# A change to a kernel

A Trainium2 kernel in raw Bass. Each change is traced through the code before it is run; then its result is given, and at the end why.

## The inputs

From the reference program:

~~~python
D_MODEL = 1024
BATCH = 1
SEQ = 512
DEPTH = 1
GLA_HEADS = 4
GLA_DK = 128
GLA_DV = 256
GLA_GATE_RANK = 16
GLA_TAU = 16.0
GLA_CHUNK = 64
NSA_HEADS = 8
NSA_GROUPS = 2
NSA_REP = NSA_HEADS // NSA_GROUPS
NSA_DH = 64
NSA_CMP_LEN = 32
NSA_CMP_STRIDE = 16
NSA_SLC_LEN = 64
NSA_N_SEL = 16
NSA_WINDOW = 512
NSA_Q_BLOCK = 128
D_FF = 2816
RMS_EPS = 1e-6
NEG = -1e30
GLA_QK_W = GLA_HEADS * GLA_DK
GLA_V_W = GLA_HEADS * GLA_DV
NSA_Q_W = NSA_HEADS * NSA_DH
NSA_KV_W = NSA_GROUPS * NSA_DH
NSA_GATE_W = NSA_HEADS * 3
IN_SPLITS = (GLA_QK_W, GLA_QK_W, GLA_V_W, GLA_V_W, GLA_GATE_RANK,
             NSA_Q_W, NSA_KV_W, NSA_KV_W, NSA_KV_W, NSA_KV_W, NSA_KV_W, NSA_KV_W,
             NSA_GATE_W, D_MODEL, D_MODEL)
IN_WIDTH = 4 * GLA_QK_W // 2 + 2 * GLA_V_W + GLA_GATE_RANK + NSA_Q_W + 6 * NSA_KV_W + NSA_GATE_W + 2 * D_MODEL
GRID_W = 64
D_MIX = D_MODEL
D_CONV = D_MIX // 2
D_ATTN = D_MIX - D_CONV
HEAD_DIM = 64
N_HEADS = D_ATTN // HEAD_DIM
CONV_WIDTH = 31
def setup_inputs(seed=0):
    out = dict(first_inputs(seed))
    for name, value in second_inputs(seed + 1).items():
        if name != "x":
            out[name + "_2"] = value
    return out
def setup_inputs(seed=0):
    import zlib
    import numpy as np
    out = dict(_drawn_inputs(seed))
    spreads = {}
    factors = {'nsa_cmp_pe_k': 8.0,
     'norm1_g_2': 8.0,
     'q_norm_g_2': 8.0,
     'k_norm_g_2': 8.0,
     'rpb_2': 8.0,
     'dw_bias_2': 20.001,
     'conv_ln_g_2': 29.197,
     'conv_ln_b_2': 31.276,
     'norm2_g_2': 5.865}
    for name, (base, spread) in spreads.items():
        noise = np.random.default_rng([zlib.crc32(name.encode()), seed]).standard_normal(out[name].shape)
        drawn = base * np.exp(spread * noise) if base else spread * noise
        out[name] = jnp.asarray(drawn.astype(out[name].dtype))
    for name, factor in factors.items():
        out[name] = (out[name] * factor).astype(out[name].dtype)
    return out
~~~

## The kernel

This version passes the check below. Parts that the changes do not touch are left out, as marked.

~~~python
from contextlib import ExitStack
import numpy as np
import concourse.bass as bass
from concourse import mybir
ALU = mybir.AluOpType
ACT = mybir.ActivationFunctionType
F32 = mybir.dt.float32
F32R = mybir.dt.float32r
I32 = mybir.dt.int32
AX = mybir.AxisListType
P = 128
S = 512
TT = S // P
D = 1024
KD = D // P
FF = 2816
KF = FF // P
# ... lines 18 to 27 left out
GW, GR, NAC = 64, 8, 16
# ... lines 29 to 38 left out
PHASES = [("in1", GRR, KD), ("r", KD, KD), ("mgn", 2 * KD, KD), ("pg", KD, KD), ("pn", KD, KD // 2),
          ("out1", KD, KD), ("gu1", 2 * KF, KD), ("dn1", KD, KF),
          ("in2", 20, KD), ("out2", KD, KD), ("gu2", 2 * KF, KD), ("dn2", KD, KF)]
CB = 8
CW = CB * P
FIRST, ROW = 16512, 512
NBANK = 4
class Phase:
    def __init__(self, name, nt, k, c0, t0, b0):
        self.name, self.nt, self.k, self.c0, self.t0, self.b0 = name, nt, k, c0, t0, b0
        if k == CB // 2:
            self.starts4 = [0, CB]
        else:
            self.starts4 = [n * k + j for n in range(4) for j in range(0, k, CB)]
# ... lines 53 to 55 left out
    def chunk_of(self, tile, k):
        if self.k == CB // 2:
            return tile // 2, (tile % 2) * self.k + k
        return tile * (self.nc4 // 4) + k // CB, k % CB
    def last_chunk(self, tile):
        return self.chunk_of(tile, self.k - 1)[0] + 1
# ... lines 62 to 68 left out
PH, NCHUNK, NTILE, NBLOCK = plan()
# ... lines 70 to 124 left out
def grid_bias(rpb):
    out = np.full((QC, GR, 3, NH, KC, GR), NEG, np.float32)
    for pat, i in enumerate((0, 1, 3)):
        for c in range(QC):
            col = QC * i + c
            first = min(max(col - NAC // 2, 0), GW - NAC)
            k0, b0 = first - KEY_BASE[i], first - col + NAC - 1
# ... lines 132 to 134 left out
def two_blocks_kernel(nc, A):
    with ExitStack() as ctx:
# ... lines 137 to 139 left out
        def sem(name):
            if name not in sems:
                sems[name] = ctx.enter_context(nc.semaphore(name))
            return sems[name]
# ... lines 144 to 148 left out
        xT = sb("xT", [P, KD, S])
        raw = sb("raw", [P, 2, CW])
        wH = sb("wH", [P, 2, CW], F32R)
        wL = sb("wL", [P, 2, CW], F32R)
# ... lines 153 to 207 left out
        with ExitStack() as ffn:
            fH = sb("fH", [P, KF, S], F32R, ffn)
            fL = sb("fL", [P, KF, S], F32R, ffn)
# ... lines 211 to 234 left out
        B = [ctx.enter_context(nc.psum_tensor(f"bank{i}", [P, S], F32)) for i in range(8)]
# ... lines 236 to 258 left out
        R_UNITS = (5, 3, 5, 3)
# ... lines 260 to 269 left out
        def in1_bank(t):
            return {4: 6, 5: 7, 6: 5, 7: 4}.get(t, t % NBANK)
        def gu1_bank(t):
            return {4: 6, 5: 7, 6: 5, 7: 4}.get(t, (PH["gu1"].t0 + t) % NBANK)
        block = ctx.enter_context(nc.Block())
        @block.sync
        def _(sp):
            def load(c_slot, c_wait, block0):
                if c_wait is not None:
                    sp.wait_ge(sem("w_lo"), c_wait)
                sp.dma_start(raw[:, c_slot, :], A["w"][:, bass.ds(block0 * P, CW)])\
                    .then_inc(sem(f"w_landed{c_slot}"), 16)
            def grid_bias(n):
                sp.dma_start(bmk[:, n // 2, (n % 2) * 4:(n % 2) * 4 + 4, :], A["bias"][:, n // 2, (n % 2) * 4:(n % 2) * 4 + 4, :])\
                    .then_inc(sem("bias_landed"), 16)
            for p in PH.values():
                n4 = p.nt // 4
                if p.c0 == 0:
                    def x_tile(kt):
                        sp.dma_start(xT[:, kt, :], A["x"][kt * P:(kt + 1) * P, :]).then_inc(sem(f"x_landed{kt}"), 16)
                    x_tile(0)
                    sp.dma_start(raw[:, 0, 0:HALF], A["w"][:, 0:HALF]).then_inc(sem("first_landed"), 16)
                    x_tile(1)
                    sp.dma_start(raw[:, 0, HALF:CW], A["w"][:, HALF:CW]).then_inc(sem("w_landed0"), 16)
                    load(1, None, p.starts4[1])
                    for kt in range(2, KD):
                        x_tile(kt)
                    sp.dma_start(ct[:, 0:2 * P], A["ct"][:, 0:2 * P]).then_inc(sem("ones_landed"), 16)
                    for j in range(2, 4):
                        load(j % 2, j - 1, p.starts4[j])
                if p.name == "in2":
                    for j in range(p.nt):
                        load((p.c0 + j) % 2, p.c0 + j - 1, p.b0 + j * CB)
                        if j == 3:
                            sp.wait_ge(sem("ffn1_done"), 1)
                            grid_bias(0)
                        if 3 <= j < 8:
                            grid_bias(j - 2)
                    continue
                with sp.Fori(1 if p.c0 == 0 else 0, n4) as it:
                    for j in range(p.nc4):
                        load((p.c0 + j) % 2, it * p.nc4 + (p.c0 + j - 1), it * p.blocks4 + (p.b0 + p.starts4[j]))
# ... lines 312 to 321 stand in the diff
                pool.wait_ge(sem("w_hi"), n)
                pool.tensor_tensor(wL[:, c_slot, :], raw[:, c_slot, :], wH[:, c_slot, :].bitcast(F32),
                                   ALU.subtract).then_inc(sem("w_lo"), 1)
            def lows(c0, c1):
                with pool.Fori(0, (c1 - c0) // 2) as it:
                    for j in range(2):
                        low((c0 + j) % 2, it * 2 + (c0 + j + 1))
                if (c1 - c0) % 2:
                    low((c1 - 1) % 2, c1)
            i2 = PH["in2"].c0
            m = PH["mgn"].c0 + 2
            pool.wait_ge(sem("first_hi"), 1)
            pool.tensor_tensor(wL[:, 0, 0:HALF], raw[:, 0, 0:HALF], wH[:, 0, 0:HALF].bitcast(F32), ALU.subtract)\
                .then_inc(sem("first_lo"), 1)
            pool.wait_ge(sem("w_hi"), 1)
            pool.tensor_tensor(wL[:, 0, HALF:CW], raw[:, 0, HALF:CW], wH[:, 0, HALF:CW].bitcast(F32), ALU.subtract)\
                .then_inc(sem("w_lo"), 1)
            low(1, 2)
            lows(2, m)
            links = 0
            def linked(ins):
                nonlocal links
                links += 1
                ins.then_inc(sem("pool_link"), 1)
                pool.wait_ge(sem("pool_link"), links)
            def head_root(h):
                pool.wait_ge(sem("gla_rs"), 2)
                rs, t = rs4[:, h, :], nx[:]
                linked(pool.tensor_tensor(t, rs, rs, ALU.mult))
                linked(pool.tensor_tensor(t, t, bT[:, h, :], ALU.mult))
                linked(pool.tensor_scalar(t, t, -0.25, 0.75, ALU.mult, ALU.add))
# ... lines 353 to 373 left out
            def add_taps(t, n):
                for u in range(t, t + n):
                    pool.wait_ge(sem("conv_mul"), u + 1)
                    pool.wait_ge(sem("conv_add"), u + 1)
                    pool.tensor_tensor(yT[:, 3, :], yT[:, 3, :], tmp[:, u % 2, :], ALU.add)\
# ... lines 379 to 383 left out
            lows(PH["out2"].c0 + 2, NCHUNK)
        @block.scalar
        def _(act):
            act.dma_start(pv[:], A["pv"]).then_inc(sem("pv_landed"), 16)
            act.preload_act_table_set("natural_log_exp_and_others")
            def high(c_slot, landed, used):
                act.wait_ge(sem(f"w_landed{c_slot}"), landed)
                if used is not None:
                    act.wait_ge(sem("chunk_done"), used)
                act.activation(wH[:, c_slot, :], raw[:, c_slot, :], ACT.Copy).then_inc(sem("w_hi"), 1)
            def ahead(p, j, it=0, last=False):
                if last and p.c0 + p.nc4 * (p.nt // 4 - 1) + j + 2 >= NCHUNK:
                    act.wait_ge(sem("chunk_done"), it * p.nc4 + (p.c0 + j + 1))
# ... lines 397 to 400 left out
                act.wait_ge(sem("chunk_done"), it * p.nc4 + (p.c0 + j + 1))
                act.activation(wH[:, s, :], raw[:, s, :], ACT.Copy).then_inc(sem("w_hi"), 1)
            def ahead_beside(p, j, it, per):
                s = (p.c0 + j) % 2
                act.wait_ge(sem(f"w_landed{s}"), it * (per * 8) + 16 * ((p.c0 + j) // 2 + 2))
                act.wait_ge(sem("chunk_done"), it * per + (p.c0 + j + 1))
                act.activation(wH[:, s, :], raw[:, s, :], ACT.Copy).then_inc(sem("w_hi"), 1)
            def gemm(p, evict=None, mid=None, sums=None):
                def body(it, tiles, base, last=False, mid=None):
                    q = 0
                    for t in range(tiles):
                        while q < p.last_chunk(t):
                            if sums is not None and q == p.last_chunk(t) - 1:
                                act.wait_ge(sem("chunk_done"), it * p.nc4 + (p.c0 + q + 1))
                                square(sums * KD + t, lambda: B[(p.t0 + t) % NBANK][:], it)
                            ahead(p, base * p.nc4 // 4 + q, it, last)
                            q += 1
                        if mid is not None and t < 2:
                            mid[t]()
                        if evict is not None:
                            evict(it, base + t)
                n4 = p.nt // 4
                if mid is not None:
                    body(0, 4, 0, mid=mid)
                    with act.Fori(1, n4) as it:
                        body(it, 4, 0)
                elif p.name == PHASES[-1][0]:
                    with act.Fori(0, n4 - 1) as it:
                        body(it, 4, 0)
                    body(n4 - 1, 4, 0, True)
                else:
                    with act.Fori(0, n4) as it:
                        body(it, 4, 0)
                if p.nt % 4:
                    body(0, p.nt % 4, n4 * 4)
# ... lines 436 to 446 left out
            def high_of_x(use, gain, ready=None, norm=None, beside=False, kts=range(KD)):
                for kt in kts:
                    if ready is not None:
                        act.wait_ge(sem(ready), kt + 1)
                    act.activation(aH[:, kt, :], xT[:, kt, :], ACT.Copy, scale=vec(gain, kt))\
                        .then_inc(sem(use + "_hi"), 1)
                    if beside:
                        square(norm * KD + kt, lambda: xT[:, kt, :])
                for kt in range(KD if norm is not None and not beside else 0):
                    square(norm * KD + kt, lambda: xT[:, kt, :])
            def load_constants(part):
                a, b = ((2 * P + (NCT - 2 * P) * (part + u) // 3) for u in range(2))
                act.dma_start(ct[:, a:b], A["ct"][:, a:b]).then_inc(sem("ct_landed"), 16)
            def load_compression():
                act.dma_start(wa2[:], A["wa2"]).then_inc(sem("small_landed"), 16)
                for name, dst in (("w2k", w2k), ("w2v", w2v)):
                    act.dma_start(dst[:], A[name]).then_inc(sem("small_landed"), 16)
            def high_of_first(kt):
                act.wait_ge(sem(f"x_landed{kt}"), 16)
                act.activation(aH[:, kt, :], xT[:, kt, :], ACT.Copy, scale=vec("g_mix_pre", kt)).then_inc(sem("h1_hi"), 1)
            def squares_of_x(a, b):
                for n in range(a, b):
                    if n >= 2:
                        act.wait_ge(sem("sq_used"), n - 1)
                    act.activation(B[6 + n % 2][:], xT[:, n, :], ACT.Square).then_inc(sem("sq_ready"), 1)
            act.wait_ge(sem("first_landed"), 16)
            act.activation(wH[:, 0, 0:HALF], raw[:, 0, 0:HALF], ACT.Copy).then_inc(sem("first_hi"), 1)
# ... lines 474 to 476 left out
            act.activation(wH[:, 0, HALF:CW], raw[:, 0, HALF:CW], ACT.Copy).then_inc(sem("w_hi"), 1)
# ... lines 478 to 495 left out
            rsqrt(1, B[4][:], D, (sem("sum_ready"), 1))
# ... lines 497 to 500 left out
            for j in range(4):
# ... lines 502 to 504 left out
                if j == 2:
                    act.dma_start(w1k[:], A["w1k"].rearrange("p (l o) -> p l o", o=DH)).then_inc(sem("small_landed"), 16)
                if j == 3:
                    act.dma_start(w1v[:], A["w1v"].rearrange("p (l o) -> p l o", o=DH)).then_inc(sem("small_landed"), 16)
# ... lines 509 to 537 left out
            act.wait_ge(sem("bank_free"), NBANK + PH["r"].t0)
# ... lines 539 to 570 left out
            def tanh_of_r(n):
                act.wait_ge(sem("bank_free"), NBANK + PH["mgn"].t0)
# ... lines 573 to 615 left out
            for kt in range(KD):
                if kt == OG_ROOM:
                    act.wait_ge(sem("chunk_done"), PH["mgn"].c0 + 2 * KD)
# ... lines 619 to 621 left out
            def gate(dst, tiles):
                act.wait_ge(sem("bank_free"), NBANK + PH["mgn"].t0 + tiles)
# ... lines 624 to 629 left out
            gemm(PH["pg"], mid=(lambda: gate(sg, KD), gate_and_split))
            def high_mix(it, t):
                act.wait_ge(sem("pn_mix"), it * 4 + (t + 1))
                act.activation(aH[:, bass.ds(it * 4 + t, 1), :], B[(PH["pn"].t0 + t) % NBANK][:].unsqueeze(1), ACT.Copy)\
                    .then_inc(sem("mix1_hi"), 1)
            gemm(PH["pn"], high_mix)
            act.preload_act_table_set("natural_log_exp_and_others")
            gemm(PH["out1"], sums=1)
            rsqrt(2, narrow(B[4]), D, (sem("sum_ready"), 2), root, narrow(B[5]))
# ... lines 639 to 643 left out
            for kt in range(KD):
                square(2 * KD + kt, lambda: xT[:, kt, :])
                if kt == 1:
                    ahead(PH["gu1"], 2)
            def swiglu(p, tag, norm, by_k=False):
# ... lines 649 to 651 left out
                def high_f(it, j):
                    act.wait_ge(sem(tag + "_f"), it * 2 + (j + 1))
                    act.activation(fH[:, bass.ds(it * 2 + j, 1), :], tmp[:, j, :].unsqueeze(1), ACT.Copy)\
# ... lines 655 to 687 left out
            swiglu(PH["gu1"], "ff1", (3, B[5][:], D, (sem("sum_ready"), 3), nr[:], B[4][:]), True)
            act.preload_act_table_set("natural_log_exp_and_others")
            gemm(PH["dn1"], sums=3)
            rsqrt(4, narrow(B[4]), D, (sem("sum_ready"), 4), root, narrow(B[5]))
# ... lines 692 to 694 left out
            def evicted(t):
                act.wait_ge(sem("bank_free"), NBANK + p.t0 + t + 1)
# ... lines 697 to 749 left out
            rsqrt(5, B[6][:], D, (sem("sum_ready"), 5), nr[:], B[5][:])
# ... lines 751 to 831 left out
            def square_and_high(t):
                square(n5 + 4 + t, lambda: xT[:, t, :], wait=(sem("bank_free"), NBANK + q.t0 + t + 1))
                if t == 4:
                    act.wait_ge(sem("out2_conv"), 1)
                act.activation(aH[:, (t + 4) % KD, :], xT[:, t, :], ACT.Copy, scale=vec("g_norm2", t)).then_inc(sem("h4_hi"), 1)
# ... lines 837 to 847 left out
            swiglu(PH["gu2"], "ff2", (7, B[4][:], D, (sem("sum_ready"), 8), nr[:], B[5][:]))
            gemm(PH["dn2"])
        @block.tensor
        def _(pe):
            def tile_products(p, it, base, tiles, H, L, first=None, mid=None, turn=0, after=None, order=None, alone=None, idle=False):
                for t in range(tiles):
                    if mid is not None and t == 2:
                        mid()
                    if not idle:
                        pe.wait_ge(sem("bank_free"), it * 4 + (p.t0 + base + t + 1))
                    bank = B[(p.t0 + base + t) % NBANK] if alone is None else alone
                    for k in range(p.k):
                        q, b = p.chunk_of(t, k)
                        q += base * p.nc4 // 4
                        s = (p.c0 + q) % 2
                        if b == 0:
                            pe.wait_ge(sem("w_lo"), it * p.nc4 + (p.c0 + q + 1))
                        if first is not None and t == 0:
                            name, base_ = first if isinstance(first, tuple) else (first, 0)
                            pe.wait_ge(sem(name), base_ + k + 1)
                        block_ = slice(b * P, (b + 1) * P) if order is None else slice(order[k] * P, (order[k] + 1) * P)
                        hi, lo = wH[:, s, block_], wL[:, s, block_]
                        ka = (k + turn) % p.k if order is None else order[k]
                        pe.matmul(bank[:], hi, H[:, ka, :], start=(k == 0), stop=False)
                        pe.matmul(bank[:], hi, L[:, ka, :], start=False, stop=False)
                        mm = pe.matmul(bank[:], lo, H[:, ka, :], start=False, stop=(k == p.k - 1))
                        if b == CB - 1 or k == p.k - 1 and p.k != CB // 2:
                            mm.then_inc(sem("chunk_done"), 1)
                        if after is not None and t == 0:
                            after(k)
            def gemm(p, H=aH, L=aL, first=None, mid=None, turn=0):
                n4 = p.nt // 4
                if first is not None:
                    tile_products(p, 0, 0, 4, H, L, first, mid, turn)
                with pe.Fori(0 if first is None else 1, n4) as it:
                    tile_products(p, it, 0, 4, H, L, turn=turn)
                if p.nt % 4:
                    tile_products(p, 0, n4 * 4, p.nt % 4, H, L)
            def beside(p, it, per, banks, units, ago):
                for u in units:
# ... lines 888 to 890 left out
                    if k == 0:
                        pe.wait_ge(sem("bank_free"), it * per + (NBANK + p.t0 + t - ago))
                        pe.wait_ge(sem("w_lo"), it * per + (p.c0 + t + 1))
                    hi, lo = wH[:, s, k * P:(k + 1) * P], wL[:, s, k * P:(k + 1) * P]
# ... lines 895 to 897 left out
                    if k == KD - 1:
                        mm.then_inc(sem("chunk_done"), 1)
# ... lines 900 to 926 left out
            def group(g, tiles=4, **kw):
                tile_products(p, 0, 4 * g, tiles, aH, aL, **kw)
            pe.wait_ge(sem("bank_free"), NBANK)
            for k in range(KD):
                s = k // 2 % 2
                blocks_ = [slice((k % 2 * 4 + t) * P, (k % 2 * 4 + t + 1) * P) for t in range(4)]
# ... lines 933 to 937 left out
                for t in range(4):
                    pe.matmul(B[t][:], wH[:, s, blocks_[t]], aH[:, k, :], start=(k == 0), stop=False)
                if k == 0:
                    pe.wait_ge(sem("first_lo"), 1)
                else:
                    pe.wait_ge(sem("w_lo"), k // 2 + 1)
                for t in range(4):
                    pe.matmul(B[t][:], wL[:, s, blocks_[t]], aH[:, k, :], start=False, stop=False)
                pe.wait_ge(sem("h1_lo"), k + 1)
                for t in range(4):
                    mm = pe.matmul(B[t][:], wH[:, s, blocks_[t]], aL[:, k, :], start=False, stop=(k == KD - 1))
                if k % 2:
                    mm.then_inc(sem("chunk_done"), 1)
# ... lines 951 to 953 left out
            for t in range(4, 8):
                if t == 7:
                    pe.wait_ge(sem("bank_free"), NBANK + 1)
                tile_products(p, 0, t, 1, aH, aL, alone=B[in1_bank(t)], idle=True)
            group(2)
            pe.wait_ge(sem("ct_landed"), 48)
            pe.wait_ge(sem("bank_free"), NBANK + p.t0 + 8)
# ... lines 961 to 967 left out
            for i, w1 in enumerate((w1k, w1v)):
                for l in range(CL):
                    for g in range(NG):
                        r = slice(g * DH, (g + 1) * DH)
# ... lines 972 to 984 left out
            for g in range(NG):
                r = slice(g * DH, (g + 1) * DH)
# ... lines 987 to 994 left out
            pe.wait_ge(sem("bank_free"), NBANK + PH["r"].t0)
            pe.wait_ge(sem("b_ready"), GH)
            pe.wait_ge(sem("attn_zero"), 1)
            with pe.Fori(0, GH) as h:
                at = [0]
                def gate_products():
                    n = R_UNITS[at[0]]
                    first = sum(R_UNITS[:at[0]])
                    beside(PH["r"], h, 2, (3,), range(first, first + n), 0)
# ... lines 1004 to 1016 left out
                for t in range(TT):
                    c = slice(t * P, (t + 1) * P)
# ... lines 1019 to 1023 left out
                for c in range(NCH - 1):
                    r = slice((c % 2) * CH, (c % 2) * CH + CH)
# ... lines 1026 to 1030 left out
                for e in range(2):
                    ec = slice(e * P, (e + 1) * P)
                    for t in range(TT):
                        pe.matmul(B[e][:, t * P:(t + 1) * P], vS[:, t, ec], attnT[:, t, :], start=True, stop=(t == 0),
                                  skip_group_check=True)
                        for c in (2 * t, 2 * t + 1):
                            if c:
                                cc = slice(c * CH, (c + 1) * CH)
# ... lines 1039 to 1047 left out
            rows = [slice(g * DH, (g + 1) * DH) for g in range(NG)]
# ... lines 1049 to 1104 left out
            pe.wait_ge(sem("bank_free"), NBANK + PH["mgn"].t0)
# ... lines 1106 to 1121 left out
            gemm(PH["pg"], first="og_lo")
            pe.wait_ge(sem("on_lo"), KD // 2)
            gemm(PH["pn"], onH, onL)
            gemm(PH["out1"], first=("bank_free", NBANK + PH["pn"].t0))
# ... lines 1126 to 1130 left out
            for k in range(KD):
                s = (p.c0 + k // 2) % 2
                if k % 2 == 0:
                    pe.wait_ge(sem("w_lo"), p.c0 + k // 2 + 1)
                blocks_ = [slice((k % 2 * 4 + t) * P, (k % 2 * 4 + t + 1) * P) for t in range(4)]
                pe.wait_ge(sem("h2_hi"), k + 1)
                for t in range(4):
                    if k == 0:
                        pe.wait_ge(sem("bank_free"), p.t0 + t + 1)
                    pe.matmul(B[gu1_bank(t)][:], wH[:, s, blocks_[t]], aH[:, k, :], start=(k == 0), stop=False)
                    pe.matmul(B[gu1_bank(t)][:], wL[:, s, blocks_[t]], aH[:, k, :], start=False, stop=False)
                pe.wait_ge(sem("h2_lo"), k + 1)
                for t in range(4):
                    mm = pe.matmul(B[gu1_bank(t)][:], wH[:, s, blocks_[t]], aL[:, k, :], start=False, stop=(k == KD - 1))
                if k % 2:
                    mm.then_inc(sem("chunk_done"), 1)
            for t in range(4, 8):
                if t == 6:
                    pe.wait_ge(sem("bank_free"), NBANK + p.t0 + 1)
                tile_products(p, 0, t, 1, aH, aL, alone=B[gu1_bank(t)], idle=True,
                              after=(lambda k: total(3 * KD, B[5]) if k == 6 else None) if t == 4 else None)
            with pe.Fori(2, p.nt // 4) as it:
                tile_products(p, it, 0, 4, aH, aL)
            gemm(PH["dn1"], fH, fL, first=("ff1_fL", 2))
# ... lines 1155 to 1163 left out
            def block_product(bank, s, b, H, L, start, stop):
                hi, lo = wH[:, s, b * P:(b + 1) * P], wL[:, s, b * P:(b + 1) * P]
# ... lines 1166 to 1190 left out
            def value_turns(pp, half):
                bank = B[6 if pp < 3 else 4]
                if half == 0:
                    pe.wait_ge(sem("bank_free"), NBANK + PH["in2"].t0 + IN2.index(("v", pp)) + 1)
# ... lines 1195 to 1205 left out
            heads = [slice(hf * DH, (hf + 1) * DH) for hf in range(2)]
# ... lines 1207 to 1243 left out
            bank0, bank1 = (B[(p.t0 + t) % NBANK] for t in range(2))
            s0, s1 = (p.c0 % 2, (p.c0 + 1) % 2)
            pe.wait_ge(sem("w_lo"), p.c0 + 1)
            pe.wait_ge(sem("bank_free"), p.t0 + 1)
            for k in range(KD):
                b = slice(k * P, (k + 1) * P)
                pe.wait_ge(sem("h3_hi"), k + 1)
                pe.matmul(bank0[:], wH[:, s0, b], aH[:, k, :], start=(k == 0), stop=False, skip_group_check=True)
                pe.matmul(bank0[:], wL[:, s0, b], aH[:, k, :], start=False, stop=False, skip_group_check=True)
                add_up(k)
            def low_products(ks):
                for k in ks:
                    pe.wait_ge(sem("h3_lo"), k + 1)
                    mm = pe.matmul(bank0[:], wH[:, s0, k * P:(k + 1) * P], aL[:, k, :], start=False, stop=(k == KD - 1), skip_group_check=True)
                return mm
            def high_products(k):
                b = slice(k * P, (k + 1) * P)
                pe.matmul(bank1[:], wH[:, s1, b], aH[:, k, :], start=(k == 0), stop=False, skip_group_check=True)
                pe.matmul(bank1[:], wL[:, s1, b], aH[:, k, :], start=False, stop=False, skip_group_check=True)
            pe.wait_ge(sem("w_lo"), p.c0 + 2)
            pe.wait_ge(sem("bank_free"), p.t0 + 2)
# ... lines 1265 to 1267 left out
            low_products(range(KD - 3, KD)).then_inc(sem("chunk_done"), 1)
            for k in range(KD):
                if k >= 2:
                    high_products(k)
                mm = pe.matmul(bank1[:], wH[:, s1, k * P:(k + 1) * P], aL[:, k, :], start=False, stop=(k == KD - 1), skip_group_check=True)
            mm.then_inc(sem("chunk_done"), 1)
            for t in range(2, NT2):
                if t >= 4:
                    pe.wait_ge(sem("bank_free"), NBANK + p.t0 + max(t - 1, 1))
                pe.wait_ge(sem("w_lo"), p.c0 + t + 1)
                for k in range(KD):
# ... lines 1279 to 1299 left out
                    mm = block_product(B[(p.t0 + t) % NBANK if t < 4 else t % 2], (p.c0 + t) % 2, k, aH[:, k, :], aL[:, k, :], k == 0, k == KD - 1)
                mm.then_inc(sem("chunk_done"), 1)
            p = PH["out2"]
            seen = set()
            for n, (t, k) in enumerate(OUT2):
# ... lines 1305 to 1322 left out
                if n % CB == 0:
                    pe.wait_ge(sem("w_lo"), p.c0 + n // CB + 1)
                if t not in seen:
                    if t == 0:
                        pe.wait_ge(sem("bank_free"), NBANK + p.t0 - 1)
# ... lines 1328 to 1332 left out
                    if t == 3:
                        pe.wait_ge(sem("bank_free"), NBANK + p.t0)
                    if t == 4:
                        pe.wait_ge(sem("na_max"), 32)
                    if t == 5:
                        pe.wait_ge(sem("conv_val"), 4)
                    if t == 6:
                        pe.wait_ge(sem("na_pTS"), 16)
                    if t == 7:
                        pe.wait_ge(sem("na_lo"), 4)
                if k < 4:
                    pe.wait_ge(sem("conv_lo"), k + 1)
                else:
                    pe.wait_ge(sem("na_lo"), k - 3)
                H, L = (aH[:, k, :], aL[:, k, :]) if k < 4 else (mH[:, k - 4, :], mL[:, k - 4, :])
                def product():
                    return block_product(B[OUT2_BANK[t]], (p.c0 + n // CB) % 2, n % CB, H, L, t not in seen, OUT2[n + 1:].count((t, k)) == 0 and
                                         all(o[0] != t for o in OUT2[n + 1:]))
                if b == 0 and slot in STEP_AT:
                    last = []
                    scores(STEP_AT[slot], lambda: last.append(product()))
                    mm = last[0]
                else:
                    mm = product()
                seen.add(t)
                if n % CB == CB - 1:
                    mm.then_inc(sem("chunk_done"), 1)
                elif n in OUT2_ALONE:
                    mm.then_inc(sem("out2_tile"), 1)
# ... lines 1362 to 1368 stand in the diff
            def link(ins):
                chain[0] += 1
                ins.then_inc(sem("dve_link"), 1)
                dve.wait_ge(sem("dve_link"), chain[0])
            dve.memset(tmp[:, 0, :], 0.0).then_inc(sem("zeros"), 1)
            dve.memset(nr[:, 0:1], 0.0).then_inc(sem("bank_free"), NBANK)
            for name, n in (("gla_head", 1), ("conv_add", 2), ("ff1_fL", 2), ("ff2_fL", 2)):
                dve.sem_inc(sem(name), n)
            def newton(n, guess=nr):
                r, x, t = nr[:], nx[:], nt_[:]
                dve.wait_ge(sem("nr_ready"), n)
                link(dve.tensor_tensor(t, guess[:], x, ALU.mult))
                link(dve.scalar_tensor_tensor(t, t, -0.5, guess[:], ALU.mult, ALU.mult))
                link(dve.scalar_tensor_tensor(r, t, 1.5, guess[:], ALU.add, ALU.mult))
            def clear_sum(n):
                if n:
                    dve.wait_ge(sem("sum_ready"), n)
                link(dve.memset(ssum[:], 0.0))
            def add_square(n, it=0):
                dve.wait_ge(sem("sq_ready"), it * 4 + (n + 1))
                dve.wait_ge(sem("sq_used"), it * 4 + n)
                dve.tensor_tensor(ssum[:], ssum[:], sq[:, n % 2, :], ALU.add).then_inc(sem("sq_used"), 1)
            def norm(n, bank, guess=nr):
                dve.wait_ge(sem("ln_ready"), n)
                link(dve.tensor_scalar(nx[:], bank[:], 1.0 / D, EPS, ALU.mult, ALU.add))
                newton(n, guess)
            def token_root(n, bank, width, guess=root):
                dve.wait_ge(sem("ln_ready"), n)
                link(dve.tensor_scalar(root_x, narrow(bank), 1.0 / width, EPS, ALU.mult, ALU.add))
# ... lines 1398 to 1400 left out
                dve.scalar_tensor_tensor(root, root_t, 1.5, guess, ALU.add, ALU.mult).then_inc(sem("root_ready"), 1)
            def low_of_x(use, gain, kt):
                dve.wait_ge(sem(use + "_hi"), kt + 1)
                dve.scalar_tensor_tensor(aL[:, kt, :], xT[:, kt, :], vec(gain, kt), aH[:, kt, :].bitcast(F32),
# ... lines 1405 to 1410 left out
            def evict(p, write, first=0, last=None):
                with dve.Fori(first, p.nt // 4 if last is None else last) as it:
                    for t in range(4):
                        dve.wait_ge(sem("chunk_done"), it * p.nc4 + (p.c0 + p.last_chunk(t)))
                        write(it, t, B[(p.t0 + t) % NBANK])
# ... lines 1416 to 1418 left out
                        .then_inc(sem("bank_free"), 1)
                return write
            def copy_and_square(p, dst, u):
# ... lines 1422 to 1424 left out
                        .then_inc(sem("bank_free"), 1)
                    add_square(u * KD + t, it)
                evict(p, write, 0, 1)
                for t in range(4, KD):
                    dve.wait_ge(sem("sq_ready"), u * KD + t + 1)
                    dve.tensor_copy(dst[:, t, :], B[(p.t0 + t) % NBANK][:]).then_inc(sem("bank_free"), 1)
# ... lines 1431 to 1433 left out
            def low_of_first(kt):
                dve.wait_ge(sem("h1_hi"), kt + 1)
                dve.scalar_tensor_tensor(aL[:, kt, :], xT[:, kt, :], vec("g_mix_pre", kt), aH[:, kt, :].bitcast(F32),
                                         ALU.mult, ALU.subtract).then_inc(sem("h1_lo"), 1)
            def add_first_squares(a, b):
                for n in range(a, b):
                    dve.wait_ge(sem("sq_ready"), n + 1)
                    dve.wait_ge(sem("sq_used"), n)
                    if n:
                        dve.tensor_tensor(ssum[:], ssum[:], B[6 + n % 2][:], ALU.add).then_inc(sem("sq_used"), 1)
# ... lines 1444 to 1456 left out
            def group(g, tiles=4):
                for t in range(4 * g, 4 * g + tiles):
                    dve.wait_ge(sem("chunk_done"), p.c0 + t + 1)
                    slot = t + IN1_FIRST if t < IN1_EARLY else t - IN1_EARLY
                    dve.tensor_tensor(pj[:, slot, :], B[(p.t0 + t) % NBANK][:], nr[:], ALU.mult)\
                        .then_inc(sem("bank_free"), 1)
            for t in range(8):
                dve.wait_ge(sem("chunk_done"), max(t + 1, 4))
                dve.tensor_tensor(pj[:, IN1_FIRST + t, :], B[in1_bank(t)][:], nr[:], ALU.mult).then_inc(sem("bank_free"), 1)
            dve.wait_ge(sem("bank_free"), NBANK + p.t0 + 8)
            for i, (tile, pe_name) in enumerate(((KCT, "pe_k"), (VCT, "pe_v"))):
                for a in range(CL // CST):
# ... lines 1469 to 1471 left out
                    dve.tensor_tensor(kin[i][:, a * CST:(a + 1) * CST, :], src, pos, ALU.add).then_inc(sem("kin_ready"), 1)
# ... lines 1473 to 1478 left out
            def log_gate(h):
                dve.wait_ge(sem("la_act"), 3 * h + 3)
                link(dve.tensor_scalar(bT[:, h, :], B[ALPHA_BANK[h]][:], vec("b_alpha", h), 0.0, ALU.add, ALU.min))
                link(dve.tensor_tensor(bT[:, h, :], bT[:, h, :], tmp[:, h % 2, :], ALU.subtract))
                dve.tensor_tensor_scan(bT[:, h, :], cst("reset"), bT[:, h, :], 0.0, ALU.mult, ALU.add)\
# ... lines 1484 to 1499 left out
            dve.wait_ge(sem("bank_free"), NBANK + PH["r"].t0)
            dve.wait_ge(sem("b_ready"), GH)
            dve.wait_ge(sem("attn_zero"), 1)
            def beside(p, it, per, t, bank, first):
                dve.wait_ge(sem("chunk_done"), it * per + (p.c0 + t + 1))
                dve.tensor_tensor(pj[:, bass.ds(it * per + (first + t), 1), :], bank[:].unsqueeze(1), nr[:].unsqueeze(1), ALU.mult)\
                    .then_inc(sem("bank_free"), 1)
            def gate_tile(h, t):
                beside(PH["r"], h, 2, t, B[3], GRR)
            with dve.Fori(0, GH) as h:
# ... lines 1510 to 1524 left out
                for c in range(NCH - 1):
# ... lines 1526 to 1529 left out
                    else:
                        dve.wait_ge(sem("gla_st"), h * (NCH - 1) + c)
                        dve.scalar_tensor_tensor(st[:, c, :], st[:, c - 1, :], dec[:, c:c + 1], u, ALU.mult, ALU.add)\
# ... lines 1533 to 1539 left out
                dve.tensor_scalar(bT[:, bass.ds(h, 1), :], B[4][:], 1.0 / DV, EPS, ALU.mult, ALU.add)\
# ... lines 1541 to 1546 left out
            def compressed(r):
                for g in range(NG):
# ... lines 1549 to 1551 left out
                    dve.tensor_tensor(scS[:, :, g, :], B[SBANK[g]][:, 0:TT * NCP].rearrange("p (i n) -> p i n", n=NCP),
                                      biasc[:, :, g, :], ALU.add).then_inc(sem("nsa_max"), 1)
# ... lines 1554 to 1558 left out
            def compressed_over_sums(r):
                dve.wait_ge(sem("cmp_exp"), r + 1)
                dve.tensor_reduce(csum[:], scS[:], AX.X, ALU.add).then_inc(sem("cmp_dve"), 1)
# ... lines 1562 to 1569 left out
            def masked_max(r, j):
# ... lines 1571 to 1574 left out
                for g in range(NG):
                    dve.wait_ge(sem("nsa_s"), (r * PER_R + j) * NG + g + 1)
                    dve.tensor_tensor_reduce(out=pS[:, k % 2, g, 0:n], in0=B[SBANK[g]][:, 0:n], in1=biasg[g][:, S - n:S],
                                             scale=-2.0 ** -r, scalar=3e38, op0=ALU.add, op1=ALU.min,
# ... lines 1579 to 1601 left out
            for s, (r, j) in enumerate(NSTEPS):
# ... lines 1603 to 1616 left out
                if (r, j) in SILU_AT:
                    n = SILU_AT[r, j]
                    dve.wait_ge(sem("r_tanh"), n + 1)
                    dve.scalar_tensor_tensor(pj[:, GRR + n, :], tmp[:, n % 2, :], 1.0, pj[:, GRR + n, :], ALU.add, ALU.mult)\
# ... lines 1621 to 1628 left out
                dve.tensor_tensor(s_, bank[:], s_, ALU.mult).then_inc(sem("bank_free"), 1)
# ... lines 1630 to 1636 left out
            def mix_bank(t):
                return B[(PH["pn"].t0 + t) % NBANK][:]
            def add_gated(t):
                p = PH["pn"]
                dve.wait_ge(sem("chunk_done"), p.c0 + t // 4 * p.nc4 + p.last_chunk(t % 4))
                dve.tensor_tensor(mix_bank(t), mix_bank(t), sgn[:, t, :], ALU.mult).then_inc(sem("pn_mul"), 1)
                dve.wait_ge(sem("pn_mul"), t + 1)
                dve.tensor_tensor(mix_bank(t), mix_bank(t), sg[:, t, :], ALU.add).then_inc(sem("pn_mix"), 1)
            def low_of_mix(t):
                dve.wait_ge(sem("mix1_hi"), t + 1)
                dve.tensor_tensor(aL[:, t, :], mix_bank(t), aH[:, t, :].bitcast(F32), ALU.subtract).then_inc(sem("bank_free"), 1)
# ... lines 1648 to 1654 left out
            def residual_and_low(src, gain, name, use, next_gain, spread, lows_last=False):
                dve.wait_ge(sem("root_spread"), spread)
                for kt in range(KD):
# ... lines 1658 to 1660 left out
                    dve.tensor_tensor(xT[:, kt, :], xT[:, kt, :], tmp[:, kt % 2, :], ALU.add).then_inc(sem(name), 1)
# ... lines 1662 to 1665 left out
            token_root(2, B[4], D, narrow(B[5]))
# ... lines 1667 to 1671 left out
            def swiglu_pair(p, tag, it, j, gate_bank, up_bank, gate_done, up_done):
                dve.wait_ge(sem("chunk_done"), it * 4 + (p.c0 + gate_done))
                dve.wait_ge(sem(tag + "_fL"), it * 2 + (j + 1))
                dve.tensor_tensor(sq[:, j, :], gate_bank[:], nr[:], ALU.mult).then_inc(sem("bank_free"), 1)
                dve.wait_ge(sem("bank_free"), it * 4 + (NBANK + p.t0 + 2 * j + 1))
                dve.sem_inc(sem(tag + "_gate"), 1)
                dve.wait_ge(sem("chunk_done"), it * 4 + (p.c0 + up_done))
                dve.tensor_tensor(tmp[:, j, :], up_bank[:], nr[:], ALU.mult).then_inc(sem("bank_free"), 1)
                dve.wait_ge(sem("bank_free"), it * 4 + (NBANK + p.t0 + 2 * j + 2))
# ... lines 1681 to 1683 left out
                dve.tensor_tensor(fL[:, bass.ds(it * 2 + j, 1), :], tmp[:, j, :].unsqueeze(1),
                                  fH[:, bass.ds(it * 2 + j, 1), :].bitcast(F32), ALU.subtract)\
                    .then_inc(sem(tag + "_fL"), 1)
            def swiglu(p, tag, first=0):
                with dve.Fori(first, p.nt // 4) as it:
                    for j in range(2):
                        swiglu_pair(p, tag, it, j, B[(p.t0 + 2 * j) % NBANK], B[(p.t0 + 2 * j + 1) % NBANK], 2 * j + 1, 2 * j + 2)
# ... lines 1691 to 1698 left out
            token_root(4, B[4], D, narrow(B[5]))
# ... lines 1700 to 1706 left out
            def out_of_psum(t):
                dve.wait_ge(sem("chunk_done"), p.c0 + t + 1)
                bank = B[(p.t0 + t) % NBANK if t < 4 else t % 2][:]
# ... lines 1710 to 1712 left out
                    dve.tensor_tensor(dst, bank, nr[:], ALU.mult).then_inc(sem("bank_free"), 1)
# ... lines 1714 to 1720 left out
                                  nrc[:].rearrange("p (c r) -> p c r", r=GR), ALU.mult).then_inc(sem("bank_free"), 1)
# ... lines 1722 to 1726 left out
            def taps(n):
                for _ in range(n):
# ... lines 1729 to 1731 left out
                    if u == 0:
# ... lines 1733 to 1735 left out
                        dve.tensor_scalar(B[7][:], up[:, c, 0:S], pv[:, w:w + 1], vec("dw_bias", c), ALU.mult, ALU.add)\
                            .then_inc(sem("conv_step"), 1)
                    else:
                        dve.wait_ge(sem("conv_step"), steps[0])
                        dve.scalar_tensor_tensor(B[7][:], up[:, c, u:u + S], pv[:, w + u:w + u + 1], B[7][:],
                                                 ALU.mult, ALU.add).then_inc(sem("conv_step"), 1)
                    steps[0] += 1
            def masked_max(s):
# ... lines 1744 to 1748 left out
                for hf in range(2):
# ... lines 1750 to 1752 left out
                    dve.tensor_tensor_reduce(out=p2[:, s % 3, hf, :], in0=src, in1=bmk[:, (0, 1, 1, 2)[i], 2 * pp + hf, :],
                                             scale=-1.0, scalar=3e38, op0=ALU.add, op1=ALU.min, accum_out=nm2[:, s, hf:hf + 1])\
# ... lines 1755 to 1763 left out
            def head_roots(pp):
                r, x, t = hroot, hroot_x, hroot_t
                dve.wait_ge(sem("qk_ln"), pp + 1)
                link(dve.tensor_scalar(x, B[6][:, 0:4 * TT], 1.0 / DH, EPS, ALU.mult, ALU.add))
# ... lines 1768 to 1770 left out
                dve.scalar_tensor_tensor(r, t, 1.5, r, ALU.add, ALU.mult).then_inc(sem("qk_root"), 1)
# ... lines 1772 to 1780 left out
            for t in range(1, NT2):
# ... lines 1782 to 1803 left out
                if t == 15:
                    dve.wait_ge(sem("conv_out"), 2)
                    dve.wait_ge(sem("sum_ready"), 4)
                    dve.tensor_tensor(ssum[:], yT[:, 0, :], yT[:, 1, :], ALU.add).then_inc(sem("ln_add"), 1)
# ... lines 1808 to 1810 left out
                if t == NT2 - 2:
                    dve.wait_ge(sem("conv_step"), 3 * TAPS)
                    dve.wait_ge(sem("ln_add"), 1)
                    dve.tensor_tensor(ssum[:], B[7][:], ssum[:], ALU.add).then_inc(sem("ln_add"), 1)
                    dve.wait_ge(sem("ln_add"), 2)
                    dve.wait_ge(sem("conv_add"), TAPS + 1)
                    dve.tensor_tensor(ssum[:], ssum[:], yT[:, 3, :], ALU.add).then_inc(sem("ln_add"), 1)
# ... lines 1818 to 1822 left out
            for j in range(4):
                dve.scalar_tensor_tensor(yT[:, j, :], B[7][:], -1.0 / S, yT[:, j, :], ALU.mult, ALU.add)\
# ... lines 1825 to 1827 left out
            dve.tensor_tensor(ssum[:], sq[:, 0, :], sq[:, 1, :], ALU.add).then_inc(sem("sq_used"), 2)
# ... lines 1829 to 1838 left out
            def scaled(j):
# ... lines 1840 to 1842 left out
                dve.tensor_scalar(yT[:, j, :], yT[:, j, :], vec("ln_b", j), None, ALU.add).then_inc(sem("conv_x"), 1)
            def silu_of_conv(j):
                dve.wait_ge(sem("conv_tanh"), j + 1)
                dve.scalar_tensor_tensor(yT[:, j, :], sq[:, j % 2, :], 1.0, yT[:, j, :], ALU.add, ALU.mult)\
# ... lines 1847 to 1880 left out
            over_sums(15)
            copied(15)
            low_out(3)
            p = PH["out2"]
            alone = list(OUT2_ALONE.values())
            def add_attended(t):
                if t in alone:
                    dve.wait_ge(sem("out2_tile"), alone.index(t) + 1)
                else:
                    dve.wait_ge(sem("chunk_done"), p.c0 + {3: 5, 5: 6, 6: 7, 7: 8}[t])
                dve.tensor_tensor(xT[:, t, :], B[OUT2_BANK[t]][:], xT[:, t, :], ALU.add).then_inc(sem("bank_free"), 1)
            def low_of_out(t):
                dve.wait_ge(sem("h4_hi"), t + 1)
                a = (t + 4) % KD
                dve.scalar_tensor_tensor(aL[:, a, :], xT[:, t, :], vec("g_norm2", t), aH[:, a, :].bitcast(F32),
                                         ALU.mult, ALU.subtract).then_inc(sem("h4_lo"), 1)
            for t in range(4):
                add_attended(t)
            for t in range(4):
                add_square(5 * KD + 4 + t)
                low_of_out(t)
            for t in range(4, KD - 1):
                add_attended(t)
            for t in range(4, KD - 1):
                add_square(5 * KD + 4 + t)
                low_of_out(t)
            add_attended(KD - 1)
            low_of_out(KD - 1)
            add_square(5 * KD + 4 + KD - 1)
# ... lines 1910 to 1918 stand in the diff
    def blocks(w):
        k, n = w.shape[0] // P, w.shape[1] // P
        return w.reshape(k, P, n, P).transpose(1, 2, 0, 3).reshape(P, -1)
    w = f["w_in"]
    z = np.zeros((D, P), np.float32)
    gw = 3 * NH
    at = np.cumsum([0, GH * DK, GH * DK, GH * DV, GH * DV, RANK, NH * DH] + 6 * [NG * DH] + [gw, D, D])
    sec = [w[:, at[i]:at[i + 1]] for i in range(len(at) - 1)]
    misc = np.concatenate([sec[4], z[:, :GATE_ROW - RANK], sec[12], z[:, :P - GATE_ROW - gw]], 1)
    nq = sec[5].reshape(D, NG, NR, DH).transpose(0, 2, 1, 3).reshape(D, NH * DH)
    k_c, v_c, k_s, v_s, k_w, v_w = sec[6:12]
    in1 = np.concatenate([sec[2], sec[0], sec[1], misc, k_c, v_c, v_s, v_w, k_s, k_w, nq], 1)
    in1 = np.concatenate([in1[:, IN1_FIRST * P:], in1[:, :IN1_FIRST * P], sec[3]], 1)
    pn = f["w_proj_nsa"].reshape(NG, NR, DH, D).transpose(1, 0, 2, 3).reshape(NH * DH, D)
    def pairs(g, u):
        return np.stack([g.reshape(D, KF, P), u.reshape(D, KF, P)], 2).reshape(D, 2 * FF)
    in2 = np.concatenate([f["w_in_2"][:, (IN2_COLUMN[a] + n) * P:(IN2_COLUMN[a] + n + 1) * P] for a, n in IN2], 1)
    out2 = blocks(f["w_out_2"]).reshape(P, KD, KD, P)
    out2 = np.stack([out2[:, t, k] for t, k in OUT2], 1).reshape(P, -1)
    gu1 = blocks(pairs(f["w_ffn_gate"], f["w_ffn_up"]))
    def first4(a):
        return np.concatenate([a[:, :4 * D].reshape(P, 4, KD, P).transpose(0, 2, 1, 3).reshape(P, 4 * D), a[:, 4 * D:]], 1)
    stream = np.concatenate(
        [first4(blocks(in1))] + [blocks(a) for a in (sec[13], sec[14], f["w_proj_gla"], pn, f["w_out"])] + [first4(gu1)]
        + [blocks(a) for a in (f["w_ffn_down"], in2)] + [out2] + [blocks(a) for a in (pairs(f["w_gate_2"], f["w_up_2"]), f["w_down_2"])]
        + [np.zeros((P, CW), np.float32)], 1)
    assert stream.shape[1] == NBLOCK * P + CW
    def cols(v):
        return v.reshape(-1, P).T
# ... lines 1948 to 1966 left out
def kernel(**inputs):
# ... lines 1968 to 1974 left out
    aps["out"] = nc.dram_tensor("out_x", (D, S), F32, kind="ExternalOutput").ap()
    two_blocks_kernel(nc, aps)
    r = run_bass_kernel_spmd(nc, [arrays], core_ids=[0])
    return np.asarray(r.results[0]["out_x"]).T.reshape(1, S, D)
~~~

## The check

Each version is built for the chip and then run in the instruction-level simulator with its race detector on. The run must end, and the outputs must be finite and agree with the reference within bounds. A version can fail by a data race, a semaphore race, a deadlock, NaN or inf, wrong values, a read of memory that it has not written, or a refusal by the build. The simulator fills memory that was never written with NaN and refuses most reads of bytes that still belong to an earlier tile.

## Change 1, to the kernel above

~~~diff
--- before.py
+++ after.py
@@ -312,10 +312,14 @@
                 for j in range(p.nt % 4):
                     c = n4 * 4 + j
                     load((p.c0 + c) % 2, p.c0 + c - 1, p.b0 + c * CB)
-            for kt in range(KD):
+            for kt in range(KD - 1):
                 sp.wait_ge(sem("bank_free"), NBANK + PH["dn2"].t0 + kt + 1)
                 sp.dma_start(A["out"][kt * P:(kt + 1) * P, :], xT[:, kt, :]).then_inc(sem("stored"), 16)
-            sp.wait_ge(sem("stored"), 16 * KD)
+            for h in range(2):
+                c = slice(h * S // 2, (h + 1) * S // 2)
+                sp.wait_ge(sem("half_added"), h + 1)
+                sp.dma_start(A["out"][D - P:D, c], xT[:, KD - 1, c]).then_inc(sem("stored"), 16)
+            sp.wait_ge(sem("stored"), 16 * (KD + 1))
         @block.gpsimd
         def _(pool):
             def low(c_slot, n):
@@ -1362,7 +1366,26 @@
                 elif (t, k) == (7, 3):
                     mm.then_inc(sem("out2_conv"), 1)
             gemm(PH["gu2"], first="h4_lo", mid=lambda: total(5 * KD + 4 + KD, B[4]), turn=4)
-            gemm(PH["dn2"], fH, fL, first=("ff2_fL", 2))
+            p = PH["dn2"]
+            tile_products(p, 0, 0, 4, fH, fL, first=("ff2_fL", 2))
+            for t in range(4, KD - 1):
+                tile_products(p, 0, t, 1, fH, fL)
+            t = KD - 1
+            halves = [(B[(p.t0 + t) % NBANK], slice(0, S // 2)), (B[4], slice(S // 2, S))]
+            pe.wait_ge(sem("bank_free"), p.t0 + t + 1)
+            for k in range(KF):
+                q, b = p.chunk_of(t, k)
+                s, blk = (p.c0 + q) % 2, slice(b * P, (b + 1) * P)
+                if b == 0:
+                    pe.wait_ge(sem("w_lo"), p.c0 + q + 1)
+                for bank, c in halves:
+                    pe.matmul(bank[:, c], wH[:, s, blk], fH[:, k, c], start=(k == 0), stop=False)
+                    pe.matmul(bank[:, c], wH[:, s, blk], fL[:, k, c], start=False, stop=False)
+                    mm = pe.matmul(bank[:, c], wL[:, s, blk], fH[:, k, c], start=False, stop=(k == KF - 1))
+                    if k == KF - 1:
+                        mm.then_inc(sem("half_done"), 1)
+                if b == CB - 1:
+                    mm.then_inc(sem("chunk_done"), 1)
         @block.vector
         def _(dve):
             chain = [0]
@@ -1910,9 +1933,14 @@
             norm(7, B[4], B[5])
             swiglu(PH["gu2"], "ff2")
             p = PH["dn2"]
-            for t in range(KD):
+            for t in range(KD - 1):
                 dve.wait_ge(sem("chunk_done"), p.c0 + (t // 4) * p.nc4 + p.last_chunk(t % 4))
                 dve.tensor_tensor(xT[:, t, :], B[(p.t0 + t) % NBANK][:], xT[:, t, :], ALU.add).then_inc(sem("bank_free"), 1)
+            t = KD - 1
+            for h in range(2):
+                c = slice(h * S // 2, (h + 1) * S // 2)
+                dve.wait_ge(sem("half_done"), h + 1)
+                dve.tensor_tensor(xT[:, t, c], B[(p.t0 + t) % NBANK if h == 0 else 4][:, c], xT[:, t, c], ALU.add).then_inc(sem("half_added"), 1)
 def lay_out(inputs):
     f = {k: np.asarray(v) for k, v in inputs.items()}
     f = {k: (v[0] if k != "x" else v[0]) for k, v in f.items()}
~~~

### Trace

**Step 1. The hunks.**
- Hunk 1 (sync). The `out` stores cover rows of tiles 0 to 6. Tile 7 goes out as two column halves after `half_added` 1 and 2. The final wait is `16 * (KD + 1)` on `stored`.
- Hunk 2 (tensor). `gemm(PH["dn2"], ...)` becomes `tile_products` for tiles 0-3, one call each for tiles 4-6, and a hand-written tile 7. Tile 7 uses two banks, B[(p.t0+7)%4] for columns 0-255 and B[4] for columns 256-511. It touches `bank_free`, `w_lo`, `half_done` and `chunk_done`.
- Hunk 3 (vector). The eviction loop covers tiles 0 to 6. Tile 7 is added in two halves after `half_done` 1 and 2, incrementing `half_added` and no longer `bank_free`.
- The scalar program is unchanged, and so are the gpsimd program and the weight stream.

**Step 2. Output stores.** For kt 0 to 6 the waits are `NBANK + t0 + 1` to `NBANK + t0 + 7`, which seven evictions supply. `A["out"][D - P:D, c]` is rows 896-1023 by 256 columns, and `xT[:, 7, c]` is [128, 256], so the shapes match. There are 7 + 2 = 9 stores of 16 each, 144 = 16 * 9. The count is right. Nothing printed waits for `bank_free` at `NBANK + t0 + 8` in dn2, since the store of kt = 7 that did so is gone.

**Step 3. Tiles 0-6 on the tensor engine.** For dn2, nt = 8, k = 22 and CB = 8. `starts4` has offsets 0, 8, 16 for each of four tiles, so, with `nc4` its length, nc4 = 12 and each tile uses 3 chunks.
- The call `tile_products(p, 0, 0, 4, fH, fL, first=("ff2_fL", 2))` is what `gemm` issued for its first group.
- For base 4, `chunk_of(0, k)` gives 0, 1, 2 and `base * p.nc4 // 4` = 12, so q is 12 to 14. Base 6 gives q = 18 to 20.
- The `bank_free` wait is `t0 + base + 1` and the bank is `(t0 + base) % 4`, the same values as it = 1 with t = base - 4 in the loop.
- `chunk_done` rises at b == 7 (k = 7, 15) and at k = 21 through `k == p.k - 1 and p.k != CB // 2`. That is three per tile and 21 after tile 6.

**Step 4. Tile 7, chunk indices and operands.** `chunk_of(7, k)` = 7 * 3 + k // 8, so q = 21, 22, 23 with b = k % 8. The `w_lo` waits are c0 + 22, c0 + 23 and c0 + 24, at k = 0, 8 and 16, and the slot parity is `(c0 + q) % 2`, as before. Each matmul takes a 128-column weight block and 256 moving columns and writes fp32 to PSUM within one bank, which is legal.

**Step 5. Do the halves spoil each other's accumulation?** As the Trainium skill's PSUM page states, `first_mm` clears written-bits over the whole 2 KiB bank in the written quadrants. The halves sit in separate banks: (t0+7)%4 is in 0 to 3, and the other is B[4]. Each bank gets one `start` at k = 0, and its remaining products add. Both halves cover all 22 blocks with hi·H, hi·L and lo·H, so the numbers are the same sum as before.

**Step 6. Is B[4] free at that point?** It held the sum for norm 7, written by `total(..., B[4])`. The scalar `rsqrt` named with B[4] and the vector `norm(7, B[4], B[5])` read it before `swiglu(PH["gu2"], "ff2")` on vector. Tile 0 of dn2 waits for `ff2_fL` up to 2 + 22, which vector increments after those reads, and its products also need scalar's fH. Order therefore exists through those semaphores, and tile 7 comes much later on the same queue. For the other bank, `wait_ge(bank_free, t0 + 8)` needs tile 3's eviction: with the initial 4, that count is reached after t0 + 4 evictions.

**Step 7. Vector's halves.** At k = 21, `mm.then_inc(sem("half_done"), 1)` sits on the last matmul of the first half and then on that of the second. Matmuls complete in program order, so value 1 means the first bank is finished and value 2 the second. Vector reads bank (t0+7)%4 while the tensor engine may be writing B[4]: different banks, so there is no collision. Each add has one PSUM input and one SBUF input, and the xT column ranges are disjoint between the halves. The sync engine reads each half after its own `half_added`. These handoffs close.

**Step 8. `chunk_done` in tile 7.** The new line is `if b == CB - 1: mm.then_inc(sem("chunk_done"), 1)`.
- k = 7: b = 7, so chunk 21 is counted and the total is c0 + 22.
- k = 15: b = 7, so chunk 22 is counted and the total is c0 + 23.
- k = 16 to 21: b = 0 to 5. No increment occurs.

The end value is c0 + 23, where the old code reached c0 + 24. Who waits for c0 + 24? Vector did, for tile 7, and now uses `half_done`. The remaining user to examine is scalar.

**Step 9. Scalar's `gemm(PH["dn2"])`.** `evict`, `mid` and `sums` are None, and `p.name == PHASES[-1][0]` holds for "dn2". Hence `body(n4 - 1, 4, 0, True)` runs with it = 1. For t = 0 to 3, `while q < p.last_chunk(t)` runs q from 0 to `last_chunk(3)` - 1 = 11, each time calling `ahead(p, q, 1, True)`.
- q = 0: `c0 + 12 + 0 + 2` is below c0 + 24, so the ordinary path waits for `chunk_done` at c0 + 13, which is met.
- q = 10: c0 + 12 + 12 = c0 + 24. The wait is `it * p.nc4 + (p.c0 + j + 1)` = c0 + 23, met after k = 15 of tile 7.
- q = 11: the wait is 12 + c0 + 12 = c0 + 24. The semaphore stops at c0 + 23.

Does this depend on the unseen value of NCHUNK from `plan()`? It does not for q = 11. If the condition failed, the fall-through line in `ahead` has the same `act.wait_ge(sem("chunk_done"), it * p.nc4 + (p.c0 + j + 1))`. Lines 397 to 400 are left out, but the printed wait precedes them when the condition holds.

**Step 10. Could a surplus increment fill the gap?** The old vector loop waited for exactly c0 + 24 before reading tile 7's bank, with the last increment on the finishing matmul. A surplus would have made that wait pass early. Nothing in the diff adds an increment elsewhere.

**Step 11. Weighing.** The arithmetic, banks, stores and half semaphores hold. The missing increment for the 24th chunk of dn2 leaves the scalar engine waiting for c0 + 24 on every schedule. The output data would be stored, but scalar never reaches the end of the block, so the run cannot end. No earlier race or refusal was found. The forecast is a hang in the scalar engine's last `chunk_done` wait.

Verdict before the run: it deadlocks (chance of passing: 3 in 100).

### Result

The version deadlocked.

~~~text
DeadlockException: Deadlock detected!
simulate(): machine quiescent with 5 timeline(s) still parked — deadlock:
  The program has branches, so an instruction said to be still to come may never run.
  Core 0: ACT is stuck at I-10464 (UnconditionalBranch, just after kernel.py:406): chunk_done (Sem132) is 234 and must be >= 235. Everything found on this core that adds to it has run; PE I-8404 (Matmult, kernel.py:1384) is the last in program order.
  Core 0: SP is stuck at I-10474 (EventSemaphore, just after kernel.py:321): barrier_Pool_Activation_PE_DVE_SP_release (Sem97) is 0 and must be >= 1. PL I-10477 (EventSemaphore) would add 4, but comes 1 instruction after I-10476, where PL is stuck.
  Core 0: DVE is stuck at I-10472 (EventSemaphore, just after kernel.py:1943): barrier_Pool_Activation_PE_DVE_SP_release (Sem97) is 0 and must be >= 1. PL I-10477 (EventSemaphore) would add 4, but comes 1 instruction after I-10476, where PL is stuck.
  Core 0: PL is stuck at I-10476 (EventSemaphore): barrier_Pool_Activation_PE_DVE_SP_gather (Sem96) is 3 and must be >= 4. ACT I-10467 (Drain, just after kernel.py:406) would add 1, but comes 1 instruction after I-10464, where ACT is stuck.
  Core 0: PE is stuck at I-10470 (EventSemaphore, just after kernel.py:1384): barrier_Pool_Activation_PE_DVE_SP_release (Sem97) is 0 and must be >= 1. PL I-10477 (EventSemaphore) would add 4, but comes 1 instruction after I-10476, where PL is stuck.
~~~

## Trying a fix

Steps 8 and 9 found this fault. ACT is parked with `chunk_done` at 234 where 235 is needed: 235 is c0 + 24, the wait at q = 11, and PE's last increment, kernel.py:1384, is the one for chunk 22. The repair must count the chunk that ends at k = 21, after both halves.

~~~diff
--- before.py
+++ after.py
@@ -1385,5 +1385,5 @@
                     if k == KF - 1:
                         mm.then_inc(sem("half_done"), 1)
-                if b == CB - 1:
+                if b == CB - 1 or k == KF - 1:
                     mm.then_inc(sem("chunk_done"), 1)
         @block.vector
~~~

At k = 21 the last matmul of the second half now also adds to `chunk_done`, so it ends at c0 + 24 = 235 and the wait at q = 11 passes. The new risk is that this one matmul carries two increments, `half_done` and `chunk_done`, which the build might refuse; no printed line shows such a pair. A race, around B[4] or the last store, is also possible but the trace's order of events speaks against it. Chance of passing: 66 in 100.

The patched version was refused by the build.

~~~text
AssertionError: I-8441: 2 semaphore updates (half_done, chunk_done) on one instruction; bass accepts 1. The compiler would reject chunk_done. Put chunk_done on a later instruction.
  line 2004, in kernel: two_blocks_kernel(nc, aps)
  line 854, in two_blocks_kernel: @block.tensor
  line 1388, in _: mm.then_inc(sem("chunk_done"), 1)
~~~

### A second try, on top of the first

The first try named the right cause, but its patch fell short: the build refused it before any run, so nothing yet shows whether the deadlock is gone. At k = 21 the second pass over `halves` puts `half_done` on its last matmul, and the patched `if b == CB - 1 or k == KF - 1` puts `chunk_done` on the same `mm`. That is the message's I-8441 with 2 updates, where 1 is accepted. The chunk's last matmul and the second half's last matmul are one instruction, so one semaphore can serve both readers. `chunk_done` has to stay for scalar's wait at c0 + 24, so `half_done` should mark only the first half, whose slice starts at 0. Vector's second half then waits for `chunk_done` at c0 + 12 + 12, the count that the old loop used for tile 7.

~~~diff
--- before.py
+++ after.py
@@ -1383,5 +1383,5 @@
                     pe.matmul(bank[:, c], wH[:, s, blk], fL[:, k, c], start=False, stop=False)
                     mm = pe.matmul(bank[:, c], wL[:, s, blk], fH[:, k, c], start=False, stop=(k == KF - 1))
-                    if k == KF - 1:
+                    if k == KF - 1 and c.start == 0:
                         mm.then_inc(sem("half_done"), 1)
                 if b == CB - 1 or k == KF - 1:
@@ -1940,5 +1940,8 @@
             for h in range(2):
                 c = slice(h * S // 2, (h + 1) * S // 2)
-                dve.wait_ge(sem("half_done"), h + 1)
+                if h == 0:
+                    dve.wait_ge(sem("half_done"), 1)
+                else:
+                    dve.wait_ge(sem("chunk_done"), p.c0 + (t // 4) * p.nc4 + p.last_chunk(t % 4))
                 dve.tensor_tensor(xT[:, t, c], B[(p.t0 + t) % NBANK if h == 0 else 4][:, c], xT[:, t, c], ALU.add).then_inc(sem("half_added"), 1)
 def lay_out(inputs):
~~~

Each matmul of tile 7 now carries at most one update. `half_done` reaches 1 and has one waiter at 1; `chunk_done` reaches 235, which serves both scalar and vector's second half, as tile 7's wait did before the change. Matmuls complete in order, so 235 covers all of B[4]. What remains is a race around B[4] or the split stores, and the order of events in steps 6 and 7 holds. Chance of passing: 90 in 100.

The patched version passed the check.

The run confirms that the count of `chunk_done` is complete, that the build accepts one update per matmul, and that the race detector finds nothing against vector's second wait; the patched version was not run on a chip. The patch cures the fault, adds no order beyond what the second half needs, and keeps the two banks and both half stores. The edits of the two tries, at three places in the code, were run only together.

## Why change 1 failed

The rule is the code's own count: every chunk of the weight stream must be counted once, no earlier than its last matmul, a partly filled chunk included. Before the change `tile_products` did this through `k == p.k - 1 and p.k != CB // 2`. The first try's refusal adds a second rule: one compute instruction carries at most one semaphore update, so an instruction that ends two things can signal both readers through one semaphore, or, as the message proposes, the second update can go on a later instruction (a compute instruction of the same engine or a drain, if it has to signal completion).

A chip would hang too: the Trainium skill's page on debugging hangs lists unsatisfiable semaphore waits as a cause. That was not run.

The trace in hindsight. The forecast before the change's run was right: steps 8 and 9 are the deciding ones, and both hold. Step 9 touched left-out lines in `ahead`, but rested on the wait printed on both of its paths. Step 10's doubt about a surplus increment is settled by the message. The parking of SP at the barrier, after its `stored` wait, bears out that the output stores had finished. The trace named no second fault, and none showed in the change itself; the refusal came from the first try's patch, whose forecast had named that risk. The patched version keeps the two-bank split, which agrees with the closings of steps 5 to 7.

To carry over. When a helper's loop is written out by hand, count its semaphore increments up to the last, partly filled chunk, and check the total against every engine that still waits on that semaphore, including engines whose code the change leaves alone. Where a new semaphore marks the same instruction as an old one, keep one of them and let both readers wait on it, or put the other update on a later compute instruction of the same engine or on a drain.
